# A change to a kernel

A Trainium2 kernel in raw Bass. Each change is traced through the code before it is run; then its result is given, and at the end why.

## The inputs

From the reference program:

~~~python
D_MODEL = 2048
BATCH = 1
SEQ = 256
DEPTH = 2
GRID_W = 64
CTX_LEN = 256
D_MLSTM = D_MODEL // 2
N_MLSTM_HEADS = 4
MLSTM_HEAD_DIM = D_MLSTM // N_MLSTM_HEADS
MLSTM_CHUNK = 64
QK_CONV = 3
N_DIR = 2
D_POOL = D_MODEL - D_MLSTM
POOL_WINDOWS = (2, 4, 8, 16)
N_POOL_GROUPS = len(POOL_WINDOWS)
POOL_GROUP_DIM = D_POOL // N_POOL_GROUPS
N_GATE = 2 * N_DIR * N_MLSTM_HEADS
N_IN_EVEN = 5 * D_MLSTM + N_GATE + 2 * D_POOL
EVEN_SPLITS = (D_MLSTM, 2 * D_MLSTM, 3 * D_MLSTM, 4 * D_MLSTM, 5 * D_MLSTM,
               5 * D_MLSTM + N_GATE, 5 * D_MLSTM + N_GATE + D_POOL)
D_SGU = D_MODEL
N_SGU_HEADS = 8
SGU_HEAD_DIM = D_SGU // N_SGU_HEADS
SGU_CHUNK = 128
N_IN_ODD = 3 * D_SGU
N_EVEN = (DEPTH + 1) // 2
N_ODD = DEPTH // 2
DEEPNORM_ALPHA = (2.0 * DEPTH) ** 0.25
DEEPNORM_BETA = (8.0 * DEPTH) ** -0.25
LN_EPS = 1e-5
DEPTH_2 = 1
PLE_DIM = 256
RMS_EPS = 1e-6
N_HEADS = 16
QK_NOPE_DIM = 128
QK_ROPE_DIM = 64
V_HEAD_DIM = 128
QK_HEAD_DIM = QK_NOPE_DIM + QK_ROPE_DIM
def setup_inputs(seed=0):
    out = dict(first_inputs(seed))
    for name, value in second_inputs(seed + 1).items():
        if name != "x":
            out[name + "_2"] = value
    return out
def setup_inputs(seed=0):
    import zlib
    import numpy as np
    out = dict(_drawn_inputs(seed))
    spreads = {}
    factors = {'ctx': 2.855,
     'conv_qk': 2.719,
     'b_igate': 64.0,
     'mh_norm_g': 5.963,
     'pool_scale': 4.221,
     'sgu_ln_g': 4.774,
     'sgu_ln_b': 7.933,
     'b_sp': 3.501,
     'b_gate_2': 8.0,
     'q_norm_2': 4.816,
     'kv_norm_2': 3.941,
     'b_rg_a_2': 64.0,
     'b_rg_x_2': 64.0,
     'ple_norm_2': 26.025,
     'conv_b_2': 5.63,
     'ffn_norm_2': 2.923}
    for name, (base, spread) in spreads.items():
        noise = np.random.default_rng([zlib.crc32(name.encode()), seed]).standard_normal(out[name].shape)
        drawn = base * np.exp(spread * noise) if base else spread * noise
        out[name] = __import__('jax').numpy.asarray(drawn.astype(out[name].dtype))
    for name, factor in factors.items():
        out[name] = (out[name] * factor).astype(out[name].dtype)
    return out
~~~

## The kernel

This version passes the check below. Parts that the changes do not touch are left out, as marked.

~~~python
from contextlib import ExitStack
import numpy as np
import concourse.bass as bass
from concourse import mybir
F32 = mybir.dt.float32
F32R = mybir.dt.float32r
U32 = mybir.dt.uint32
BF16 = mybir.dt.bfloat16
ALU = mybir.AluOpType
ACT = mybir.ActivationFunctionType
AX = mybir.AxisListType.X
P = 128
T = 256
D = 2048
# ... lines 15 to 17 left out
NBUF = 4
HALF = UNIT // 2
TILES = 4
# ... lines 21 to 24 left out
ROW = 64
PAD = 8
# ... lines 27 to 31 left out
TG = 8
GR = 4
NG = KC // GR
# ... lines 35 to 54 left out
STAGES = [
# ... lines 56 to 83 left out
    ("pq", "NNNN", 4, 1, "D"),
    ("sk", "P", 1, 0, "D"),
    ("peer_u0", "NNNN", I2 // 4, 1, "A"),
    ("peer_v0", "NNNN", I2 // 4, 0, "D"),
    ("peer_u1", "NNNN", I2 // 4, 1, "A"),
    ("peer_v1", "NNNN", I2 // 4, 0, "D"),
# ... lines 90 to 95 stand in the diff
    u = n = p = td = ta = t = 0
    out = {}
    for name, pattern, iters, tiles, eng in STAGES:
        s = Stage()
        s.name, s.pattern, s.iters, s.tiles, s.eng = name, pattern, iters, tiles, eng
        s.u0, s.n0, s.p0, s.t0, s.td, s.ta = u, n, p, t, td, ta
        s.npi, s.ppi = pattern.count("N"), pattern.count("P")
# ... lines 103 to 108 stand in the diff
        made = s.npi * iters * tiles
        t += made
        if eng == "A":
# ... lines 112 to 123 left out
def program(nc, A, out):
    with ExitStack() as ctx:
# ... lines 126 to 134 left out
        hb = [fixed(f"unit_hi{i}", [P, HALF], F32R) for i in range(NBUF)]
        lb = [fixed(f"unit_lo{i}", [P, HALF], F32R) for i in range(NBUF)]
# ... lines 137 to 139 left out
        mod = fixed("mod", [P, 96, 2], F32)
# ... lines 141 to 148 left out
        KB = 1024
        def zone(name, kb, shape, dt=F32):
            off = z0 + int(kb * KB)
            assert off + int(np.prod(shape[1:])) * 4 <= nc.sbuf_usable_end, (name, off)
            return place(name, shape, dt, off)
        bank = [ctx.enter_context(nc.psum_tensor(f"bank{i}", [P, 512], F32)) for i in range(8)]
        sems = {}
        def S(name):
            if name not in sems:
                sems[name] = ctx.enter_context(nc.semaphore(name))
            return sems[name]
        slot_loaded = [S(f"slot_loaded{i}") for i in range(RING)]
        hi_done, lo_done, half_done = S("hi_done"), S("lo_done"), S("half_done")
        plain_done = S("plain_done")
        tile_free = {"D": S("tile_free_dve"), "A": S("tile_free_act")}
        def V(name, i=0, n=1):
            return vec[:, VOFF[name] + i:VOFF[name] + i + n]
# ... lines 166 to 173 left out
        xl = [zone("xl_hi", 0, [P, KC, T], F32R), zone("xl_lo", 16, [P, KC, T], F32R)]
# ... lines 175 to 186 left out
        gq = zone("gate_q", 108, [64, 512])
        sigo = zone("sig_o", 32, [P, 8, T])
        y0 = zone("y0", 40, [P, KC, T])
# ... lines 190 to 201 stand in the diff
        hsq = zone("h_square", 117.25, [P, T])
        arow = zone("ada_rows", 0, [2, 2 * D])
        acc = zone("ada_acc", 110.25, [P, D])
# ... lines 205 to 262 left out
        SPLITS = {
# ... lines 264 to 270 left out
        def _(sp):
            sp.dma_start(cond[:], A["cond"]).then_inc(S("cond_in"), 16)
            def release(s, pos, it):
                if s.pattern[pos] == "N":
                    n = s.n0 + s.pattern[:pos].count("N")
                    sp.wait_ge(lo_done, 2 * (n + it * s.npi) + 2)
# ... lines 277 to 280 left out
            for s in ORDER:
# ... lines 282 to 296 left out
                if s.iters > 1:
                    assert L % RING == 0
                    with sp.Fori(1, s.iters) as it:
                        for pos in range(L):
                            load(s.u0 + pos + it * L, pos, it, False)
            for g in range(NG):
                sp.wait_ge(S("final"), g + 1)
                sp.dma_start(out[:, g * GR:(g + 1) * GR, :], h[:, g * GR:(g + 1) * GR, :]).then_inc(S("out_done"), 16)
# ... lines 305 to 311 stand in the diff
                    if b - a == 1:
                        body(a, False)
                        continue
                    with eng.Fori(a, b) as it:
                        body(it, False)
            body(s.iters - 1, True)
        @block.gpsimd
        def _(pool):
# ... lines 320 to 327 stand in the diff
            for s in ORDER:
                if s.npi:
                    def body(it, last):
                        for j in range(s.npi):
                            if j == 1 and isinstance(it, int) and it == 0:
                                split_lo(s.name)
                            n = s.n0 + j + it * s.npi
                            slot = (s.u0 + s.npos[j]) % RING
                            for f in range(2):
                                b = (2 * (s.n0 + j) + f) % NBUF
                                pool.wait_ge(hi_done, 2 * n + f + 1)
                                pool.tensor_tensor(lb[b][:], ring[slot][:, f * HALF:(f + 1) * HALF],
                                                   hb[b][:].bitcast(F32), ALU.subtract).then_inc(lo_done, 1)
# ... lines 341 to 347 left out
                    if s.name in ("peer_u0", "peer_u1"):
                        pool.wait_ge(S("gate_parts"), 1)
                        with pool.Fori(0, T // TG // 2) as it:
                            for k in range(2):
                                before = int(s.name[-1]) * (T // TG) + k + 1
                                pool.wait_ge(S("hot_2"), before + it * 2)
                                pool.wait_ge(S("g_done"), before + it * 2)
# ... lines 355 to 360 left out
        def _(pe):
            def moving_ready(name, g):
                before, done, n = SPLITS[name][3:]
                uses = before // NG
                if g < n:
# ... lines 366 to 372 stand in the diff
                    b = (2 * (s.n0 + j) + f) % NBUF
# ... lines 374 to 383 stand in the diff
                                mm = pe.matmul(bank[(s.t0 + tile[m]) % TILES][:, 0:T],
                                               w[b][:, (i % 8) * P:(i % 8 + 1) * P], mv[x][:, k, :],
                                               start=(k == 0 and w is hb and x == 0),
                                               stop=(k == per_tile - 1 and w is lb))
                    mm.then_inc(half_done, 1)
            def ada_sum(b):
                pe.wait_ge(plain_done, PLAN["out0"].p0 + KC if b == 3 else 2 * KC + KC * (b + 1))
                for c in range(KC):
                    mm = pe.matmul(bank[4][:, 64 + b * KC + c:65 + b * KC + c], (acc3 if b == 3 else acc)[:, c * P:(c + 1) * P],
                                   ones[:, 0:1], start=True, stop=True, skip_group_check=True)
                mm.then_inc(S("ada_sum"), 1)
            def run(name, movs=None, per_tile=KC, extra=None, mid=None):
                s = PLAN[name]
                if s.td:
                    pe.wait_ge(tile_free["D"], TILES + s.td)
                if s.ta:
                    pe.wait_ge(tile_free["A"], TILES + s.ta)
                def body(it, last):
                    j = 0
                    for pos, kind in enumerate(s.pattern):
                        if kind == "P":
                            continue
                        n_unit(s, movs, per_tile, it, j)
# ... lines 407 to 413 stand in the diff
                pe.wait_ge(slot_loaded[u % RING], 16 * (u // RING + 1))
                return ring[u % RING]
            def feature_sum(src, dst, ready, value, done):
                n = src.shape[1]
                for k in range(n):
                    if k % GR == 0 and (k == 0 or n == KC):
                        pe.wait_ge(S(ready), value + k // GR)
                    mm = pe.matmul(dst, ones, src[:, k, :], start=(k == 0), stop=(k == n - 1))
                mm.then_inc(S(done), 1)
            def acc_sum(dst, value, done):
                pe.wait_ge(S("h_acc"), value)
                pe.matmul(dst, ones, hacc[:], start=True, stop=True).then_inc(S(done), 1)
# ... lines 426 to 441 left out
            def v_transposes(j):
                pe.wait_ge(tile_free["D"], TILES + sv.td + 2 * (j + 1))
# ... lines 444 to 471 left out
            pe.wait_ge(tile_free["A"], TILES + PLAN["poolw"].ta)
            pe.wait_ge(tile_free["D"], TILES + PLAN["poolw"].td)
            for g in range(4):
                for j in range(2):
                    for k in range(2):
                        i = (g * 2 + k) * 2 + j
                        mv = upad[:, 2 * g + k, :].rearrange("p (r c) -> p r c", r=4)[:, :, PAD:PAD + ROW]
# ... lines 479 to 481 left out
            def gates_bc(i):
# ... lines 483 to 485 left out
                for r, row in enumerate((mrow, erow)):
                    pick = ident[0:64, 32 * d + hd:32 * d + hd + 1].to_broadcast([64, P])
                    mm = pe.matmul(bank[7][:, r * T:(r + 1) * T], pick, row[:], start=True, stop=True,
                                   skip_group_check=True)
# ... lines 490 to 499 left out
            def prob_value(i):
# ... lines 501 to 504 left out
                order = [(0, 0, T), (1, 0, T), (2, 0, T), (3, P, T)] if d == 0 else \
                        [(0, 0, T), (1, 0, T), (3, 0, T), (2, 0, P)]
                num, den = bank[2 * (i % 2)], bank[2 * (i % 2) + 1]
                for c in range(3):
                    for n, (t, a, b) in enumerate(order):
                        dst = den[:, a:b] if c == 2 else num[:, c * T + a:c * T + b]
                        lhs = ones if c == 2 else vv[:, t, hd * 256 + c * P:hd * 256 + (c + 1) * P]
                        mm = pe.matmul(dst, lhs, pt[i % 2][:, t, a:b], start=(n == 0), stop=(n == 3),
                                       skip_group_check=True)
# ... lines 514 to 527 left out
            for i in range(2 * NH + 2):
# ... lines 529 to 531 left out
                    scores(i // 2 + 1)
                if i < 2 * NH:
                    prob_value(i)
                if i >= 2:
                    head_sum((i - 2) // 2, i % 2)
            run("out0", [xl])
            acc_sum(bank[5][:, 0:T], 1, "ln0_sum")
            feature_sum(sq0, bank[6][:, 0:T], "ln0_in", 1, "ln0_sum")
            ada_sum(3)
            run("v1", [xl])
            acc_sum(bank[5][:, 0:T], 2, "lnv_sum")
            feature_sum(sq1, bank[6][:, 0:T], "lnv_in", 1, "lnv_sum")
            run("u1", [xl])
            pe.wait_ge(S("v1_norm"), NG)
            for g in range(8):
# ... lines 547 to 556 left out
            for c in range(KC):
# ... lines 558 to 560 left out
                for t in range(2):
                    pe.matmul(b[:, t * P:(t + 1) * P], vt1[:, t, c * P:(c + 1) * P], w[:, (c // 2) * P:(c // 2 + 1) * P],
                              start=True, stop=False, skip_group_check=True)
                    mm = pe.matmul(b[:, t * P:(t + 1) * P], ones[0:1, :],
                                   w[0:1, HALF + (c // 2) * P:HALF + (c // 2 + 1) * P], start=False, stop=True,
                                   skip_group_check=True)
# ... lines 567 to 591 left out
            pe.wait_ge(tile_free["D"], TILES + PLAN["ao"].td)
# ... lines 593 to 636 left out
            pe.wait_ge(tile_free["D"], TILES + PLAN["rg"].td)
            for c in range(KC):
# ... lines 639 to 641 left out
                ma = pe.matmul(b[:, 0:T], wa[:, c * P:(c + 1) * P], xcv[:, c, :], start=True, stop=True,
                               skip_group_check=True)
                mx_ = pe.matmul(b[:, T:2 * T], wx[:, c * P:(c + 1) * P], xcv[:, c, :], start=True, stop=True,
                                skip_group_check=True)
# ... lines 646 to 658 left out
            pe.wait_ge(tile_free["D"], TILES + PLAN["sk"].td)
# ... lines 660 to 674 left out
            for r in range(2):
# ... lines 676 to 695 left out
                pe.wait_ge(tile_free["A"], TILES + s.ta)
                pe.wait_ge(S("g_used"), (r + 1) * (T // TG) + 2)
                def body(it, first, r=r, s=s):
                    for j in range(4):
                        n = s.n0 + j + it * 4
                        pe.wait_ge(S("wr_ready"), r * I2 + j + 1 + it * 4)
                        for f in range(2):
                            b = (2 * (s.n0 + j) + f) % NBUF
                            pe.wait_ge(lo_done, 2 * n + f + 1)
                            for c in range(8):
                                cc = 8 * f + c
                                o = bank[cc // 2][:, (cc % 2) * T:(cc % 2 + 1) * T]
                                for w_, x in ((hb, 0), (hb, 1), (lb, 0)):
                                    mm = pe.matmul(o, w_[b][:, c * P:(c + 1) * P], wr[j % 2][:, x, :],
                                                   start=(first and j == 0 and cc % 2 == 0 and w_ is hb and x == 0),
                                                   stop=False, skip_group_check=True)
                            mm.then_inc(half_done, 1)
# ... lines 713 to 721 left out
        def _(act):
            def hi(n, place):
                slot, loads, n_static = place
                act.wait_ge(slot_loaded[slot], 16 * loads)
                for f in range(2):
                    b = (2 * n_static + f) % NBUF
                    act.wait_ge(half_done, 2 * n + f + 1)
                    act.activation(hb[b][:], ring[slot][:, f * HALF:(f + 1) * HALF], ACT.Copy).then_inc(hi_done, 1)
            def ahead(s, j, it, last):
                L = len(s.pattern)
                n = s.n0 + j + 1 + it * s.npi
                if j + 1 < s.npi:
                    u = s.u0 + s.npos[j + 1]
                    hi(n, (u % RING, u // RING + 1 + it * (L // RING), s.n0 + j + 1))
                elif not last:
                    u = s.u0 + s.npos[0]
                    hi(n, (u % RING, u // RING + 1 + (it + 1) * (L // RING), s.n0 + s.npi))
                else:
# ... lines 740 to 748 stand in the diff
            def root(ap):
                roots[0] += 1
                act.preload_act_table(ACT.Sqrt)
                act.wait_ge(S("var_ready"), roots[0])
                act.activation(ap, ap, ACT.Sqrt).then_inc(S("root_done"), 1)
            def run(name, evac=None, first=(), mid=None, table=None):
                s = PLAN[name]
                if table is not None:
                    act.preload_act_table(table)
# ... lines 758 to 770 stand in the diff
                return t[:, bass.ds(i, 1), :].rearrange("p a t -> p (a t)")
            act.wait_ge(S("cond_in"), 16)
            act.activation(flat(cond[:]), flat(cond[:]), ACT.Silu).then_inc(S("cond_ready"), 1)
            act.wait_ge(plain_done, 4)
            act.dma_start(vec[:], A["vec"]).then_inc(S("vec_in"), 16)
            act.dma_start(con[:], A["con"]).then_inc(S("con_in"), 16)
            act.dma_start(h[:], A["xT"]).then_inc(S("x_in"), 16)
            act.wait_ge(plain_done, 16)
            act.dma_start(tc_[:], A["ctxT"]).then_inc(S("ctx_in"), 16)
# ... lines 780 to 783 left out
            for b in (1, 3, 5, 7):
                act.activation(arow[:, b * 512:(b + 1) * 512], bank[b][0:2, :], ACT.Copy).then_inc(S("ada_rows"), 1)
# ... lines 786 to 793 left out
            def alpha_x(i):
                if i:
                    act.wait_ge(S("h1_ready"), 1)
                act.activation(flat(h[:]), flat(h[:]), ACT.Copy, scale=ALPHA).then_inc(S(f"ax{i}"), 1)
            run("k", first=(lambda: alpha_x(0),))
            run("q")
            act.wait_ge(tile_free["D"], TILES + PLAN["q"].td)
            act.activation(flat(kk[:]), flat(kk[:]), ACT.Silu).then_inc(S("k_silu"), 1)
            act.wait_ge(tile_free["D"], TILES + PLAN["o"].td)
            act.activation(flat(qq[:]), flat(qq[:]), ACT.Silu).then_inc(S("q_silu"), 1)
            run("o", lambda i, ps: act.activation(at_chunk(sigo, i), ps, ACT.Sigmoid), table=ACT.Sigmoid)
# ... lines 805 to 811 stand in the diff
                if i >= 3 and i % 2:
                    g = (i - 3) // 2
                    act.wait_ge(S("hc"), g + 1)
                    act.activation(flat(hq[:]), flat(hs[:, 2 * g:2 * g + 2, :]), ACT.Square
# ... lines 816 to 822 stand in the diff
            by_group(xl[0], tx, ACT.Copy, "xm1_tmp", 0, "xm1_hi")
            run("v1", first=(lambda: alpha_x(1),))
            by_group(sq1, vf, ACT.Square, "lnv_c", 0, "lnv_in")
# ... lines 826 to 839 left out
            act.dma_start(con2[:], A["con2"]).then_inc(S("con2_in"), 16)
# ... lines 841 to 844 left out
            for i, (a, b) in enumerate(((6, 10), (0, 6))):
                root(rstd[:])
                act.wait_ge(S("c_norm"), i + 1)
                act.activation(flat(cn[0][:, a:b, :]), flat(cr[:, a:b, :]), ACT.Copy).then_inc(S("cn_hi"), 1)
# ... lines 849 to 851 left out
            def o_hi(hd):
                act.wait_ge(S("att_o"), hd + 1)
                act.activation(oh[0][:, hd, :], bank[5 + hd % 2][:, 0:T], ACT.Copy).then_inc(S("o_hi"), 1)
# ... lines 855 to 868 left out
            for c in range(KC):
# ... lines 870 to 874 left out
                act.activation(xr[:, c, :], b[:, 0:T], ACT.Sigmoid, bias=V("b_ra", c)).then_inc(S("rg_r"), 1)
                if c >= 2:
                    act.wait_ge(S("ix_used"), c - 1)
                act.activation(rw[:, c % 2, :], b[:, T:2 * T], ACT.Sigmoid, bias=V("b_rx", c)).then_inc(S("rg_used"), 1)
# ... lines 879 to 909 left out
            for r in range(2):
# ... lines 911 to 913 left out
                def u_body(it, last, r=r, s=s):
                    for j in range(4):
                        ahead(s, j, it, last)
                        act.wait_ge(half_done, NBUF + 2 * (s.n0 + j + it * 4) + 2)
                        act.activation(at_chunk(W, j + it * 4), bank[(s.t0 + j) % TILES][:, 0:T],
                                       ACT.Gelu_apprx_tanh).then_inc(tile_free["A"], 1)
# ... lines 920 to 935 left out
                def v_body(it, last, r=r, s=s):
                    for j in range(4):
                        act.wait_ge(half_done, NBUF + 2 * (s.n0 + j + it * 4) - 2)
# ... lines 939 to 944 left out
            act.dma_start(pt_x[:], A["pT"]).then_inc(S("p_in"), 16)
            rms(3)
            act.wait_ge(S("p_in"), 16)
            act.activation(flat(pt_r[:, 0, :, :]), flat(pt_x[:]), ACT.Copy).then_inc(S("p_hi"), 1)
# ... lines 949 to 952 left out
        def _(dve):
            seq_sem = S("dve_seq")
            seq = [0, 0]
            def go(ins):
                seq[0] += 1
                return ins.then_inc(seq_sem, 1)
            def sync():
                dve.wait_ge(seq_sem, seq[1] + seq[0])
            def chunks(body, name=None):
                for c in range(KC):
# ... lines 963 to 978 stand in the diff
                while pos < len(s.pattern) and s.pattern[pos] == "P":
                    u, before = s.u0 + pos, s.pattern[:pos].count("P")
                    k = s.k0 + before + it * s.ppi
                    a = acc3 if s.name == "out0" else acc
                    dve.wait_ge(slot_loaded[u % RING], 16 * (u // RING + 1 + it * (len(s.pattern) // RING)))
                    dve.wait_ge(plain_done, s.p0 + before + it * s.ppi)
# ... lines 985 to 989 left out
            def ada_start(b):
                if b in (1, 2):
                    dve.wait_ge(S("ada_sum"), b)
                go(dve.memset(acc3[:] if b == 3 else acc[:], 0.0)); sync()
            def ada_only(name):
                s = PLAN[name]
                def body(it):
                    for j in range(s.npi):
                        ada(s, j, it)
                loop(s.iters, 0, body)
            def run(name, evac, per=0):
                s = PLAN[name]
                def body(it):
                    for j in range(s.npi):
                        ada(s, j, it)
                        for tl in range(s.tiles):
                            f = 1
                            if s.tiles > 2 or name == "uq":
                                f = ((tl + 1) * PER_TILE[name] - 1) // 8
# ... lines 1009 to 1017 stand in the diff
                if isinstance(i, int):
                    return t[:, i, a:b]
                return t[:, bass.ds(i, 1), a:b].rearrange("p a t -> p (a t)")
            def vcol(name, i):
                return V(name, i) if isinstance(i, int) else vec[:, bass.ds(VOFF[name] + i, 1)]
            def mcol(i, s):
                return mod[:, i, s:s + 1] if isinstance(i, int) else \
                    mod[:, bass.ds(i, 1), s:s + 1].rearrange("p a s -> p (a s)")
# ... lines 1026 to 1035 stand in the diff
                go(dve.tensor_scalar(w, z, 2.0, None, ALU.add)); sync()
                go(dve.reciprocal(w, w)); sync()
                go(dve.tensor_tensor(w, w, z, ALU.mult)); sync()
# ... lines 1039 to 1051 left out
            def layer_norm(x, total, sum_sem, centred, each, name, scaled=None):
# ... lines 1053 to 1056 left out
                dve.wait_ge(S(centred), NG)
# ... lines 1058 to 1066 left out
            def add_acc(x, s, i):
                dve.wait_ge(tile_free["D"], TILES + s.td + i)
                return dve.tensor_tensor(hacc[:], hacc[:], x, ALU.add)
            def add_square(x, s, i):
                sync()
                dve.wait_ge(tile_free["D"], TILES + s.td + i)
                go(dve.tensor_tensor(hsq[:], x, x, ALU.mult)); sync()
                return dve.tensor_tensor(hacc[:], hacc[:], hsq[:], ALU.add)
            def acc_done(s):
                dve.wait_ge(tile_free["D"], TILES + s.td + s.npi * s.iters * s.tiles)
                event("h_acc")
            def event(name):
                sync()
                dve.memset(tick[:], 0.0).then_inc(S(name), 1)
                dve.wait_ge(S(name), events.setdefault(name, 0) + 1)
                events[name] += 1
            events = {}
            for i, (sem_, n) in enumerate(((half_done, NBUF), (tile_free["D"], TILES), (tile_free["A"], TILES),
# ... lines 1085 to 1097 left out
            for x, s, tmp, name in ((h, 0, tl_, "x_in"), (tc_, 1, tc_, "ctx_in")):
                dve.wait_ge(S(name), 16)
                def body(c, x=x, s=s, tmp=tmp):
                    go(dve.tensor_scalar(at(tmp, c), at(x, c), mcol(16 + c, s), mcol(c, s), ALU.mult, ALU.add))
# ... lines 1102 to 1105 left out
            dve.wait_ge(half_done, NBUF + 2 * s.n0 + 2)
            for m in range(2):
# ... lines 1108 to 1111 left out
                dve.tensor_copy(gf[:, a:a + T], ps[64:128, 0:T]).then_inc(tile_free["D"], 1)
            dve.wait_ge(tile_free["D"], TILES + 2)
# ... lines 1114 to 1122 left out
            def v_step(i):
# ... lines 1124 to 1126 left out
                dve.wait_ge(half_done, NBUF + 2 * (sv.n0 + i) + 2)
                for m in range(2):
                    dve.tensor_copy(vst[:, j % 2, m, :], bank[(sv.t0 + 2 * j + m) % TILES][:, 0:T]
                                    ).then_inc(tile_free["D"], 1)
# ... lines 1131 to 1167 left out
            def k_body(it):
                for j in range(s.npi):
                    ada(s, j, it)
                    dve.wait_ge(half_done, NBUF + 2 * (s.n0 + j + it * s.npi) + 2)
                    for m in range(2):
                        conv3("conv_k", kk, it * s.npi + j, bank[(s.t0 + 2 * j + m) % TILES][:, 0:T], T - m * T
                              ).then_inc(tile_free["D"], 1)
# ... lines 1175 to 1180 left out
            dve.wait_ge(half_done, NBUF + 2 * PLAN["q"].n0)
# ... lines 1182 to 1185 left out
            dve.wait_ge(tile_free["D"], TILES + PLAN["zp"].td)
            dve.wait_ge(S("ada_sum"), 3)
            go(dve.tensor_tensor(mod[:, 32:80, 0], bank[4][:, 64:112], V("ada_b", 32, 48), ALU.add)); sync()
# ... lines 1189 to 1202 left out
            event("pooled")
            dve.wait_ge(plain_done, PLAN["poolw"].p0 + 1)
            dve.wait_ge(tile_free["A"], TILES + PLAN["poolw"].ta)
            for c in range(8):
# ... lines 1207 to 1212 stand in the diff
                num, den = bank[2 * (i % 2)], bank[2 * (i % 2) + 1]
                dve.wait_ge(S("num_done"), i + 1)
                go(dve.scalar_tensor_tensor(dn[:], den[:, 0:T], -1.0, ebc[i % 2][:], ALU.mult, ALU.max)); sync()
                go(dve.tensor_tensor(dn2[:], den[:, 0:T], dn[:], ALU.max)); sync()
                go(dve.reciprocal(dn[:], dn2[:])); sync()
                dst = hs[:, 2 * hd:2 * hd + 2, :] if d == 0 else ht[:]
# ... lines 1219 to 1224 left out
            def probs_args(i):
# ... lines 1226 to 1230 left out
                dve.tensor_copy(ebc[i % 2][:], bank[7][:, T:2 * T]).then_inc(S("bc_used"), 1)
# ... lines 1232 to 1271 left out
            for i in range(2 * NH + 3):
# ... lines 1273 to 1281 left out
                    head_centre((i - 3) // 2)
                if 2 <= i <= 2 * NH and i % 2 == 0:
# ... lines 1284 to 1292 stand in the diff
            dve.wait_ge(S("ax0"), 1)
            def residual(name, col):
                s = PLAN[name]
                acc_start()
                def evac(i, ps, _):
                    go(dve.scalar_tensor_tensor(at(h, i), ps, mcol(col + i, 0), at(h, i), ALU.mult, ALU.add)); sync()
                    return add_acc(at(h, i), s, i)
                run(name, evac, per=4)
                acc_done(s)
            ada_start(3)
            residual("out0", 32)
            def body(c):
                go(dve.tensor_scalar(tx[:, c, :], h[:, c, :], mcol(64 + c, 1), mcol(48 + c, 1), ALU.mult, ALU.add))
            layer_norm(h, (bank[5], bank[6]), "ln0_sum", "ln0_c", body, "xm1_tmp")
            lo_rest("v1")
            for c in range(KC):
                go(dve.tensor_scalar(h[:, c, :], h[:, c, :], V("pln_g", c), V("pln_b", c), ALU.mult, ALU.add))
            event("h1_ready")
            dve.wait_ge(S("ada_sum"), 4)
            go(dve.tensor_tensor(mod[:, 80:96, 0], bank[4][:, 112:128], V("ada_b", 80, 16), ALU.add)); sync()
            acc_start()
            def v1_evac(i, ps, _):
                go(dve.tensor_copy(at(vf, i), ps)); sync()
                return add_acc(at(vf, i), PLAN["v1"], i)
            run("v1", v1_evac, per=4)
            acc_done(PLAN["v1"])
            def body(c):
                go(dve.tensor_scalar(vf[:, c, :], vf[:, c, :], V("sgu_g", c), V("sgu_b", c), ALU.mult, ALU.add))
            layer_norm(vf, (bank[5], bank[6]), "lnv_sum", "lnv_c", body, "v1_norm")
# ... lines 1322 to 1334 left out
            dve.wait_ge(tile_free["A"], TILES + PLAN["wsp"].ta)
# ... lines 1336 to 1341 left out
            def body(c):
                go(dve.tensor_scalar(h[:, c, :], h[:, c, :], V("pln_g", 16 + c), V("pln_b", 16 + c), ALU.mult, ALU.add))
            layer_norm(h, (bank[5], bank[6]), "ln1_sum", "ln1_c", body, "h_ready")
            def normed(i, g, dst, name):
                dve.wait_ge(S("rms_sum"), i)
                inv_sqrt(rstd[:], bank[0 if i == 3 else 7][:, 0:T], D, RMS_EPS)
                def body(c):
                    go(dve.scalar_tensor_tensor(at(dst, c), at(h, c), vcol(g, c), rstd[:], ALU.mult, ALU.mult))
# ... lines 1350 to 1352 left out
            run("cc", lambda i, ps, _: dve.tensor_copy(at(cr, i), ps))
            dve.wait_ge(tile_free["D"], TILES + PLAN["uv"].td)
# ... lines 1355 to 1386 left out
            dve.wait_ge(tile_free["D"], TILES + PLAN["ao"].td)
# ... lines 1388 to 1448 left out
            def ga_mult(a, b):
                for c in range(a, b):
                    dve.wait_ge(tile_free["A"], TILES + PLAN["ga"].ta + c + 1)
# ... lines 1452 to 1466 left out
            dve.wait_ge(tile_free["A"], TILES + PLAN["gr"].ta)
# ... lines 1468 to 1471 left out
            dve.wait_ge(tile_free["A"], TILES + PLAN["ro"].ta)
# ... lines 1473 to 1476 left out
            dve.wait_ge(tile_free["D"], TILES + PLAN["wo"].td)
# ... lines 1478 to 1488 left out
            run("pq", lambda i, ps, _: dve.tensor_copy(at(pqq, i), ps))
# ... lines 1490 to 1514 left out
            for t in range(2):
# ... lines 1516 to 1522 left out
                dst = gg[:, t, 2, :, :]
# ... lines 1524 to 1561 left out
            for r in range(2):
# ... lines 1563 to 1578 left out
                dve.wait_ge(tile_free["A"], TILES + PLAN[f"peer_v{r}"].ta)
# ... lines 1580 to 1599 left out
                dve.wait_ge(half_done, NBUF + 2 * (s.n0 + s.npi * s.iters))
# ... lines 1601 to 1611 left out
            dve.wait_ge(tile_free["A"], TILES + PLAN["pp"].ta)
# ... lines 1613 to 1620 left out
def columns(v):
    return np.asarray(v).reshape(-1, P).T
def units(w, per=1):
# ... lines 1624 to 1629 stand in the diff
    c = {"ident": np.eye(P), "ones": np.ones((P, P)), "tri_u": np.triu(np.ones((P, P))),
         "tri_l": np.tril(np.ones((P, P))), "iota": np.tile(np.arange(P), (P, 1))}
    pos = np.arange(ROW)
    inv = []
    for w in (2, 4, 8, 16):
        low, high = np.maximum(pos - w // 2, 0), np.minimum(pos + (w - 1 - w // 2), ROW - 1)
# ... lines 1636 to 1648 left out
    return (np.concatenate([c[n] for n, _ in CON], 1).astype(np.float32),
            np.concatenate([c2[n] for n, _ in CON2], 1).astype(np.float32))
def layout(a):
    f = np.float32
    w = np.zeros((N_UNITS, P, UNIT), f)
    def put(name, ns, ps=None):
        s = PLAN[name]
        if ns is not None:
            at = [s.u0 + it * len(s.pattern) + p for it in range(s.iters) for p in s.npos]
            w[at[:len(ns)], :, :ns.shape[2]] = ns
        if ps is not None:
            at = [s.u0 + it * len(s.pattern) + p for it in range(s.iters)
                  for p, kind in enumerate(s.pattern) if kind == "P"]
            w[at, :, :ps.shape[2]] = ps
    ada = a["ada_w"].reshape(2, KC, P, 3, D).transpose(0, 3, 1, 2, 4).reshape(6, KC, P, D)
# ... lines 1664 to 1666 left out
    ada = ada.reshape(6 * KC, P, D)
# ... lines 1668 to 1673 left out
    left = 32
    cols = {"q": 0, "k": m, "v": 2 * m, "o": 3 * m, "zm": 4 * m, "up": gc + 16, "zp": gc + 16 + m}
    for name in ("v", "k", "q", "o", "zm", "up", "zp"):
        n = PLAN[name].ppi * PLAN[name].iters
        put(name, units(we[:, cols[name]:cols[name] + m]), ada[left:left + n] if n else None)
        left += n
# ... lines 1680 to 1697 stand in the diff
    put("ga", units(wi[:, o + 2 * D:o + 3 * D]))
    put("gr", units(wi[:, o + 3 * D:o + 4 * D]))
    ukv = a["w_ukv_2"][0].reshape(512, HEADS, 2, P)
    put("uk", units(ukv[:, :, 0].reshape(512, D), 4))
    put("uv", units(ukv[:, :, 1].reshape(512, D), 4))
    uq = a["w_uq_2"][0].reshape(768, HEADS, 192)
    uq = np.concatenate([uq[:, :, 0:128].reshape(768, -1), uq[:, :, 128:].reshape(768, -1)], 1)
    put("uq", units(uq, 2))
# ... lines 1706 to 1721 stand in the diff
        for d in range(2):
            gb[i, 32 * d:32 * d + 4] = a[name][0, d]
    v = {"ada_b": a["ada_b"], "pln_g": a["post_ln_g"], "pln_b": a["post_ln_b"],
# ... lines 1725 to 1746 left out
~~~

## The check

Each version is built for the chip and then run in the instruction-level simulator with its race detector on. The run must end, and the outputs must be finite and agree with the reference within bounds. A version can fail by a data race, a semaphore race, a deadlock, NaN or inf, wrong values, a read of memory that it has not written, or a refusal by the build. The simulator fills memory that was never written with NaN and refuses most reads of bytes that still belong to an earlier tile. The race detector takes semaphore waits and drains, with what follows from them, as order. Queue order serves between TensorE's matmuls and transposes, except in the row-tile case below; on another engine it does not order a compute instruction's write after an earlier compute instruction's read, whatever the distance. It also counts as data races, when nothing orders them, two engines on one PSUM bank and 32-partition quadrant, reads included; two matmuls from different row tiles of one tiling mode into one bank and quadrant; and two Pool instructions in which different Q7 cores both read or both write the same 16 partitions, the cores being counted from each operand's start partition. A wait on an engine's compute instruction covers its earlier compute instructions. Most reads of SBUF or PSUM bytes last written under another tensor's name are refused, padding included.

## Change 1, to the kernel above

~~~diff
--- before.py
+++ after.py
@@ -90,6 +90,10 @@
     ("pg", "NNNN", 4, 1, "A"),
     ("pp", "NN", 1, 8, "D"),
 ]
+LEAD = ("out0", "v1", "out1", "cc", "ro", "wo", "pq", "pg")
+FIRST = {"out0": (2, 3, 0, 1)}
+def group_order(name):
+    return FIRST.get(name, (0, 1, 2, 3))
 class Stage:
     pass
 def plan():
@@ -103,6 +107,7 @@
         s.k0 = (p if p < 80 else p - 1) % KC
         s.npos = [i for i, k in enumerate(pattern) if k == "N"]
         s.base = s.ta if eng == "A" else s.td
+        s.lead = name in LEAD
         u += len(pattern) * iters
         n += s.npi * iters
         p += s.ppi * iters
@@ -190,12 +195,12 @@
         silm, silp = y0[:, 0:8, :], y0[:, 8:16, :]
         upad = zone("u_pad", 56, [P, 8, 4 * ROWP])
         ps_ = [zone("pool_a", 106, [P, 8, ROWP]), zone("pool_b", 108.5, [P, 8, ROWP])]
-        pt = [zone("probs0", 0, [P, 4, T]), zone("probs1", 4, [P, 4, T])]
-        hs = zone("h_sum", 8, [P, 8, T])
-        ebc = [zone("ebc0", 16, [P, T]), zone("ebc1", 17, [P, T])]
-        dn = zone("dn", 18, [P, T])
-        dn2 = zone("dn2", 19, [P, T])
-        ht = zone("h_tmp", 20, [P, 2, T])
+        pt = [zone("probs0", 56, [P, 4, T]), zone("probs1", 60, [P, 4, T])]
+        hs = zone("h_sum", 98, [P, 8, T])
+        ebc = [zone("ebc0", 112, [P, T]), zone("ebc1", 113, [P, T])]
+        dn = zone("dn", 114, [P, T])
+        dn2 = zone("dn2", 115, [P, T])
+        ht = zone("h_tmp", 64, [P, 2, T])
         hq = zone("h_sq", 106, [P, 2, T])
         hr = zone("h_rstd", 108, [P, 4, T])
         hacc = zone("h_acc", 116.25, [P, T])
@@ -305,7 +310,7 @@
             sp.wait_ge(S("out_done"), 16 * NG)
         def iterations(eng, s, body, mid=None, peel=0):
             if s.iters > 1:
-                cuts = sorted({0, peel, s.iters - 1} | (set() if mid is None else {mid[0]}))
+                cuts = sorted({0, s.iters - 1} | set(range(1, peel + 1)) | (set() if mid is None else {mid[0]}))
                 for a, b in zip(cuts, cuts[1:]):
                     if mid is not None and a == mid[0]:
                         mid[1]()
@@ -320,8 +325,8 @@
             def split_lo(name):
                 if name in SPLITS:
                     pair, src, hi_name, before, done, n = SPLITS[name]
-                    for g in range(n):
-                        pool.wait_ge(S(hi_name), before + g + 1)
+                    for i, g in enumerate(group_order(name)[:n]):
+                        pool.wait_ge(S(hi_name), before + i + 1)
                         pool.tensor_tensor(flat(pair[1][:, g * GR:(g + 1) * GR, :]), flat(src[:, g * GR:(g + 1) * GR, :]),
                                            flat(pair[0][:, g * GR:(g + 1) * GR, :]).bitcast(F32), ALU.subtract
                                            ).then_inc(S(done), 1)
@@ -366,7 +371,24 @@
                     pe.wait_ge(S(done), uses * n + g + 1)
                 else:
                     pe.wait_ge(S(done + "_dve"), uses * (NG - n) + g - n + 1)
+            def lead_unit(s, mv, j):
+                n = s.n0 + j
+                moving_ready(s.name, j)
+                for f in range(2):
+                    b = (2 * n + f) % NBUF
+                    pe.wait_ge(lo_done, 2 * n + f + 1)
+                    for i in range(8 * f, 8 * f + 8):
+                        k = GR * group_order(s.name)[j] + i // 4
+                        for w, x in ((hb, 0), (hb, 1), (lb, 0)):
+                            mm = pe.matmul(bank[(s.t0 + i % 4) % TILES][:, T:2 * T],
+                                           w[b][:, (i % 8) * P:(i % 8 + 1) * P], mv[x][:, k, :],
+                                           start=(j == 0 and i < 4 and w is hb and x == 0),
+                                           stop=(j == 3 and i >= 12 and w is lb), skip_group_check=True)
+                    mm.then_inc(half_done, 1)
             def n_unit(s, movs, per_tile, it, j):
+                if s.lead and isinstance(it, int) and it == 0 and j < 4:
+                    lead_unit(s, movs[0], j)
+                    return
                 n_tiles = s.tiles // len(movs)
                 n = s.n0 + j + it * s.npi
                 for f in range(2):
@@ -374,10 +396,10 @@
                     pe.wait_ge(lo_done, 2 * n + f + 1)
                     for i in range(8 * f, min(8 * f + 8, n_tiles * per_tile)):
                         t, k = i // per_tile, i % per_tile
-                        if s.name in SPLITS and isinstance(it, int) and it == 0 and j == 0 and k % GR == 0:
+                        if s.name in SPLITS and not s.lead and isinstance(it, int) and it == 0 and j == 0 and k % GR == 0:
                             moving_ready(s.name, k // GR)
                         tile = [(j * n_tiles + t) * len(movs) + m for m in range(len(movs))]
-                        if k == 0:
+                        if k == 0 and not (s.lead and isinstance(it, int) and it * s.npi + j < 8):
                             pe.wait_ge(tile_free[s.eng], s.base + tile[-1] + 1 + it * (s.npi * s.tiles))
                         for w, x in ((hb, 0), (hb, 1), (lb, 0)):
                             for m, mv in enumerate(movs):
@@ -407,7 +429,7 @@
                         if extra is not None:
                             extra(it, j)
                         j += 1
-                iterations(pe, s, body, mid, 1 if name in SPLITS else 0)
+                iterations(pe, s, body, mid, 2 if s.lead else 1 if name in SPLITS else 0)
             def slot_wait(name, i=0):
                 s = PLAN[name]
                 u = s.u0 + i
@@ -740,9 +762,9 @@
                     u = first_n_after(s)
                     if u is not None :
                         hi(n, (u % RING, u // RING + 1, s.n0 + s.npi * s.iters))
-            def by_group(dst, src, func, ready, before, done):
-                for g in range(NG):
-                    act.wait_ge(S(ready), before + g + 1)
+            def by_group(dst, src, func, ready, before, done, order=(0, 1, 2, 3), a=0, b=NG):
+                for i, g in list(enumerate(order))[a:b]:
+                    act.wait_ge(S(ready), before + i + 1)
                     act.activation(flat(dst[:, g * GR:(g + 1) * GR, :]), flat(src[:, g * GR:(g + 1) * GR, :]), func
                                    ).then_inc(S(done), 1)
             roots = [0]
@@ -758,13 +780,18 @@
                 def body(it, last):
                     for j in range(s.npi):
                         ahead(s, j, it, last)
-                        if evac is not None:
+                        if evac is not None and s.lead and isinstance(it, int) and it == 0:
+                            if j == 3:
+                                act.wait_ge(half_done, NBUF + 2 * (s.n0 + 3) + 2)
+                                for i in range(4):
+                                    evac(i, bank[(s.t0 + i) % TILES][:, T:2 * T]).then_inc(tile_free["A"], 1)
+                        elif evac is not None:
                             act.wait_ge(half_done, NBUF + 2 * (s.n0 + j + it * s.npi) + 2)
                             i = j + it * s.npi
                             evac(i, bank[(s.t0 + j) % TILES][:, 0:T]).then_inc(tile_free["A"], 1)
                         if first and isinstance(it, int) and it == 0 and j < len(first):
                             first[j]()
-                iterations(act, s, body, mid, 1 if first else 0)
+                iterations(act, s, body, mid, 1 if first or s.lead else 0)
             def at_chunk(t, i):
                 if isinstance(i, int):
                     return t[:, i, :]
@@ -805,7 +832,11 @@
             run("zm", lambda i, ps: act.activation(at_chunk(silm, i), ps, ACT.Silu), table=ACT.Silu)
             run("up")
             run("zp", lambda i, ps: act.activation(at_chunk(silp, i), ps, ACT.Silu), table=ACT.Silu)
+            y0_order = group_order("out0")
+            by_group(xl[0], y0, ACT.Copy, "y0", 0, "y0_hi", y0_order, 0, 2)
             for i in range(2 * NH + 3):
+                if i == 7:
+                    by_group(xl[0], y0, ACT.Copy, "y0", 0, "y0_hi", y0_order, 2, 3)
                 if i < 2 * NH:
                     act.wait_ge(S("args"), i + 1)
                     act.activation(flat(pt[i % 2][:]), flat(pt[i % 2][:]), ACT.Exp, scale=-1.0).then_inc(S("gexp"), 1)
@@ -816,7 +847,7 @@
                                    ).then_inc(S("hn_sq"), 1)
                 if i >= 4 and i % 2 == 0:
                     root(hr[:, (i - 4) // 2, :])
-            by_group(xl[0], y0, ACT.Copy, "y0", 0, "y0_hi")
+            by_group(xl[0], y0, ACT.Copy, "y0", 0, "y0_hi", y0_order, 3, 4)
             run("out0")
             by_group(sq0, h, ACT.Square, "ln0_c", 0, "ln0_in")
             root(rstd[:])
@@ -963,16 +994,16 @@
                     body(c)
                     if name is not None and c % GR == GR - 1:
                         event(name)
-            def loop(n, per, body):
-                if n == 1:
-                    body(0)
+            def loop(n, per, body, first=0):
+                if n - first == 1:
+                    body(first)
                     return
                 start = seq[0]
-                with dve.Fori(0, n) as it:
-                    seq[1] = it * per
+                with dve.Fori(first, n) as it:
+                    seq[1] = (it - first) * per
                     body(it)
                 assert seq[0] - start == per, (seq[0] - start, per)
-                seq[0] = start + n * per
+                seq[0] = start + (n - first) * per
                 seq[1] = 0
             def ada(s, j, it):
                 pos = s.npos[j] + 1
@@ -1009,9 +1040,16 @@
                             if tl == 0 or s.tiles > 2 or name == "uq":
                                 dve.wait_ge(half_done, NBUF + 2 * (s.n0 + j + it * s.npi) + f + 1)
                             i = j * s.tiles + tl + it * (s.npi * s.tiles)
+                            if s.lead and isinstance(it, int) and it == 0 and j < 4:
+                                if j == 3:
+                                    for q in range(4):
+                                        evac(q, bank[(s.t0 + q) % TILES][:, T:2 * T], q).then_inc(tile_free["D"], 1)
+                                continue
                             evac(i, bank[(s.t0 + j * s.tiles + tl) % TILES][:, 0:T], j * s.tiles + tl
                                  ).then_inc(tile_free["D"], 1)
-                loop(s.iters, per, body)
+                if s.lead and s.iters > 1:
+                    body(0)
+                loop(s.iters, per, body, 1 if s.lead and s.iters > 1 else 0)
             def at(t, i, a=None, b=None):
                 w = t.shape[2]
                 a, b = 0 if a is None else a, w if b is None else b
@@ -1026,10 +1064,10 @@
             def lo(pair, src, hi_name, value, done):
                 dve.wait_ge(S(hi_name), value)
                 dve.tensor_tensor(pair[1], src, pair[0].bitcast(F32), ALU.subtract).then_inc(S(done), 1)
-            def lo_rest(name):
+            def lo_rest(name, a=0, b=NG):
                 pair, src, hi_name, before, done, n = SPLITS[name]
-                for g in range(n, NG):
-                    dve.wait_ge(S(hi_name), before + g + 1)
+                for i, g in list(enumerate(group_order(name)))[a or n:b]:
+                    dve.wait_ge(S(hi_name), before + i + 1)
                     dve.tensor_tensor(group(pair[1], g), group(src, g), group(pair[0], g).bitcast(F32), ALU.subtract
                                       ).then_inc(S(done + "_dve"), 1)
             def log1p(z, w, w2, acc):
@@ -1207,6 +1245,8 @@
                 go(dve.scalar_tensor_tensor(silp[:, c, :], bank[c // 2][:, (c % 2) * T:(c % 2 + 1) * T],
                                             V("pool_s", c), silp[:, c, :], ALU.mult, ALU.mult))
             event("yp_done")
+            event("y0")
+            event("y0")
             tri = {0: C("tri_u"), 1: C("tri_l")}
             def h_math(i):
                 hd, d = i // 2, i % 2
@@ -1284,9 +1324,9 @@
                     head_gate((i - 2) // 2)
                 if i >= 4 and i % 2 == 0:
                     head_out((i - 4) // 2, value)
-            for g in range(2):
-                event("y0")
-            lo_rest("out0")
+                if i == 8:
+                    lo_rest("out0", 2, 3)
+            lo_rest("out0", 3, 4)
             go(dve.tensor_tensor(mod[:, 64:80, 1], mod[:, 64:80, 0], V("pln_g", 0, KC), ALU.mult))
             go(dve.tensor_tensor(mod[:, 48:64, 1], mod[:, 64:80, 0], V("pln_b", 0, KC), ALU.mult)); sync()
             go(dve.tensor_tensor(mod[:, 48:64, 1], mod[:, 48:64, 1], mod[:, 48:64, 0], ALU.add)); sync()
@@ -1624,6 +1664,9 @@
     k, n = w.shape
     a = w.reshape(k // P, P, n // P // per, per, P).transpose(2, 1, 3, 0, 4)
     return a.reshape(n // P // per, P, -1)
+def lead_units(w, order=(0, 1, 2, 3)):
+    a = w.reshape(NG, GR, P, -1, P)[list(order), :, :, 0:4]
+    return np.concatenate([a.transpose(0, 2, 1, 3, 4).reshape(NG, P, -1), units(w)[4:]])
 def feature_major(x):
     return np.ascontiguousarray(np.asarray(x).reshape(x.shape[0], -1, P).transpose(2, 1, 0))
 def constants():
@@ -1680,18 +1723,18 @@
     assert left == 80
     pw = a["pool_w"][0].reshape(4, 2, P, 2, P).transpose(2, 0, 1, 3, 4).reshape(1, P, -1)
     put("poolw", None, pw)
-    put("out0", units(a["w_out_even"][0]), ada[left:])
+    put("out0", lead_units(a["w_out_even"][0], group_order("out0")), ada[left:])
     wo = a["w_in_odd"][0]
     put("u1", units(wo[:, 0:D]))
-    put("v1", units(wo[:, D:2 * D]))
+    put("v1", lead_units(wo[:, D:2 * D]))
     put("z1", units(wo[:, 2 * D:]))
     sp = np.concatenate([a["w_sp"][0].transpose(2, 0, 1).reshape(P, -1),
                          np.broadcast_to(a["b_sp"][0].reshape(1, -1), (P, 8 * P))], 1)
     put("wsp", None, sp[None])
-    put("out1", units(a["w_out_odd"][0]))
+    put("out1", lead_units(a["w_out_odd"][0]))
     wi = a["w_in_2"][0]
     kr = wi[:, 1280:1344]
-    put("cc", units(np.concatenate([wi[:, 0:1280], kr, kr], 1)))
+    put("cc", lead_units(np.concatenate([wi[:, 0:1280], kr, kr], 1)))
     o = 1344
     put("xr", units(wi[:, o:o + D]))
     put("yr", units(wi[:, o + D:o + 2 * D]))
@@ -1706,16 +1749,16 @@
     put("ao", units(a["w_attn_o_2"][0]))
     put("rg", None, np.stack([a["w_rg_a_2"][0].transpose(1, 0, 2).reshape(P, -1),
                               a["w_rg_x_2"][0].transpose(1, 0, 2).reshape(P, -1)]))
-    put("ro", units(a["w_rnn_o_2"][0]))
-    put("wo", units(a["w_out_2"][0]))
-    put("pq", units(a["w_peer_q_2"][0]))
+    put("ro", lead_units(a["w_rnn_o_2"][0]))
+    put("wo", lead_units(a["w_out_2"][0]))
+    put("pq", lead_units(a["w_peer_q_2"][0]))
     put("sk", None, a["peer_subkeys_2"][0].reshape(16, NKEY, P).transpose(2, 0, 1).reshape(1, P, -1))
     pu = a["peer_u_2"][0].reshape(NKEY, NKEY, KC, P).transpose(1, 3, 2, 0).reshape(NKEY, P, -1)
     pv = a["peer_v_2"][0].reshape(NKEY, NKEY, D).transpose(1, 0, 2)
     for r in range(2):
         put(f"peer_u{r}", pu[r * I2:(r + 1) * I2])
         put(f"peer_v{r}", pv[r * I2:(r + 1) * I2])
-    put("pg", units(a["w_ple_gate_2"][0]))
+    put("pg", lead_units(a["w_ple_gate_2"][0]))
     put("pp", units(a["w_ple_proj_2"][0], 8))
     gb = np.zeros((2, P), f)
     for i, name in enumerate(("b_igate", "b_fgate")):
~~~

### Trace

1. The hunks, in order.
   - `LEAD`, `FIRST`, `group_order`: eight stages get a new first-four-unit form. `out0` visits groups 2, 3, 0, 1.
   - `s.lead` is a new flag.
   - `pt`, `hs`, `ebc`, `dn`, `dn2`, `ht` move from 0–22 KiB to 56–66, 98–106 and 112–116 KiB.
   - `iterations`: `peel=2` now cuts at both 1 and 2.
   - `split_lo` follows the group order.
   - `lead_unit`: PE writes `bank[(s.t0 + i % 4) % TILES][:, T:2 * T]`.
   - `n_unit`: the `tile_free` wait is dropped for lead units numbered below 8.
   - ACT `by_group` takes an order and a range; ACT and DVE `run` evacuate four tiles at j == 3.
   - The `y0` copies are spread over the head loop, and two `y0` events move earlier.
   - `loop` takes `first`; `lo_rest` takes a range; `lead_units` repacks the weights.

2. Weight packing. `lead_units` reshapes to (4 groups, 4 k, P, n, P), keeps tiles 0..3 and transposes to (g, P, k, n, P). Column block i of unit j is thus k = 4·order[j] + i // 4, tile i % 4. REDACTED For `out0`, j = 0, i = 5: k = 9, tile 1 on both sides. The values agree.

3. Accumulation flags. Does a start clear another open group? In `lead_unit`, `start` holds for j = 0, i = 0..3 with `hb`, x = 0, once in each of four distinct banks. Later matmuls in j = 0..3 go without start into the same columns T:2T, where the bits are set, so they add. Unit 4 starts at columns 0:T of bank t0 and clears the bank's bits, but tile 0 took its last matmul in unit 3 (i = 12). Only bits are cleared, so its sums remain. The numbers hold.

4. Entry to a lead stage. Could j = 0 meet an older evacuation? `run` on PE waits `tile_free["D"] >= TILES + s.td` and the same for A, so all earlier tiles have left. That closes the entry as far as those tiles go.

5. Units 4 to 7. With `peel=2` and iters 4, the cuts are 0, 1, 2, 3, so iteration 1 runs with an integer `it`. For a four-N pattern such as `pq`, iteration 1, j = 0 is unit 4: `it * s.npi + j` = 4 < 8, so the guard `if k == 0 and not (s.lead and isinstance(it, int) and it * s.npi + j < 8)` skips the wait. The old wait was `tile_free >= s.base + 0 + 1 + 4` = base + 5. With TILES = 4 credits that meant that tile 0 was evacuated. Tile 4 goes to `bank[(s.t0 + tile[m]) % TILES][:, 0:T]`, whose bank index is t0 % 4.

6. The matching reader in a DVE stage. At j == 3 DVE waits `half_done >= NBUF + 2*(n0+3) + 2`, then runs `evac(q, bank[(s.t0 + q) % TILES][:, T:2 * T], q)` for q = 0..3. q = 0 reads bank t0, 128 partitions, columns 256:512. Unit 4 writes the same bank and quadrants at columns 0:256. The columns differ, so no bytes are lost by plain overlap, but the Trainium skill's PSUM page makes bank × quadrant the unit of collision, disjoint columns included. Does anything order the read before the write?

7. The remaining waits of unit 4 on PE come down to `lo_done >= 2n + f + 1`. Pool's subtraction waits on `hi_done >= 2n + f + 1`. ACT's `hi` waits on `slot_loaded` and `half_done >= 2n + f + 1`; less the NBUF = 4 credits, that is half f of unit n−2, for unit 4 a half of unit 2. For the slot, SP's N release waits on `lo_done` of an older unit. In `pq`, pattern `"NNNN"` with no P units, no link of this chain passes through a DVE evacuation of tiles 0..3. PE finishes unit 3, DVE is released by that `half_done`, and PE goes straight to unit 4. Reader and writer share only the predecessor, and nothing orders them.

8. Could `out0` be protected by its P units? A P slot's release may wait on `plain_done`, incremented by DVE. Its pattern and RING are left out. DVE's `ada(s, 3, 0)` comes before the four evacuations in the same body, so only increments from iteration 1 onward would cover them. `v1` and the later lead stages do not need that question: `put("v1", lead_units(...))` has no P part. Its evacuation is slow besides: `go(dve.tensor_copy(at(vf, i), ps)); sync()` and then an add per tile, while unit 4 can have its lo half ready.

9. The ACT-evacuated form, `pg` (`"NNNN", 4, 1, "A"`). At j == 3, `ahead(s, 3, ...)` issues `hi` for unit 4 first. Then comes `act.wait_ge(half_done, NBUF + 2 * (s.n0 + 3) + 2)` and the four reads. Unit 4's `hi_done` precedes the reads, so PE may write bank t0 while ACT reads it. The same fault occurs there.

10. Unit 8. `it * s.npi + j` = 8 restores the wait: base + 9, five evacuations, so tile 4 is out before its 0:T half is reused. The gap covers units 4..7 only.

11. The `y0` chain. Two early events make `y0` = 2, and ACT copies groups 2 and 3 of `y0` into `xl[0]` (8–16 KiB), which the moved `pt` no longer occupies. At i == 7 ACT waits for 3, which should come from `head_out(1)` at DVE i = 6; its root is issued by ACT at i = 6. At DVE i == 8, `lo_rest("out0", 2, 3)` waits for the third `y0_hi`, issued by ACT at i = 7. No cycle appears. The event inside `head_out` is in left-out lines.

12. Moved zones. `ebc`, `dn`, `dn2` at 112–116 KiB lie inside `ada_acc` (110.25–118.25). DVE waits `ada_sum >= 3` before the head work, and `out0` uses `acc3`, so that reuse is ordered. `pt` lies over `u_pad`, whose PE reads are before `plain_done` of `poolw`, waited by DVE before the `silp` products. `hs` at 98–106 has left-out neighbours, so nothing is claimed there.

13. DVE counts. `body(0)` adds `per` to `seq[0]`; the loop from 1 sets `seq[1] = (it - 1) * per` and ends with `start + 3 * per`. For four units with one `go` each, per = 4 holds, the four evacuations at j = 3 included.

14. Weighing. Arithmetic, packing, counts and the `y0` order hold on the printed lines. The removed `tile_free` wait leaves a PE write and a DVE read (an ACT read in `pg`) on one bank and quadrant unordered, on every schedule as far as happens-before goes. The race detector should report it at the first lead stage without another link, `out0` or `v1`, before any output is compared. The forecast is a PSUM bank conflict.

Verdict before the run: it fails with a data race (chance of passing: 7 in 100).

### Result

The version failed with a data race.

~~~text
PsumBankConflict: PSUM bank conflict (core 0): PE WRITE(bank2) and the earlier DVE READ(bank2) both use PSUM bank 2, partitions 0-31, and nothing orders them: the earlier instruction is DVE instruction #456 and engine PE is only synchronized with DVE instructions through #453.
Prior Instruction I-26179 : DVE TensorScalarPtr wait:S[half_done]>=126 out=[dt.float32@resid_61_set:[[4096, 128], [1, 256]]] in=[dt.float32@bank2_set+256:[[512, 128], [1, 256]], dt.float32@mod_64_set+64:[[192, 128], [1, 1]], dt.float32@resid_61_set:[[4096, 128], [1, 256]]] op0=AluOpType.mult reverse0=False op1=AluOpType.add reverse1=False apply_transpose=False is_tensor_scalar_addr=False is_scalar_tensor_tensor=True is_tensor_tensor_scan=False negate_second_output=False  update:S[dve_seq]++1
Current Instruction I-8365 :  PE Matmult wait:S[lo_done]>=123 out=[dt.float32@bank2_set:[[512, 128], [1, 256]]] in=[dt.float32r@xl_hi_72_set:[[4096, 128], [1, 256]], dt.float32r@unit_hi2_55_set:[[1024, 128], [1, 128]]] start_tensor_calc=True stop_tensor_calc=False tile_size=(128, 128) tile_position=(0, 0) 
~~~

## Trying a fix

Steps 5 to 7 found this fault. In `out0`, `half_done>=126` sets `n0` to 57 and `lo_done>=123` is unit 61, the fifth. DVE #456 is `evac(0)` on bank 2; PE is ordered only through #453. The `< 8` guard must go, for `pg` too.

~~~diff
--- before.py
+++ after.py
@@ -400,5 +400,5 @@
                             moving_ready(s.name, k // GR)
                         tile = [(j * n_tiles + t) * len(movs) + m for m in range(len(movs))]
-                        if k == 0 and not (s.lead and isinstance(it, int) and it * s.npi + j < 8):
+                        if k == 0:
                             pe.wait_ge(tile_free[s.eng], s.base + tile[-1] + 1 + it * (s.npi * s.tiles))
                         for w, x in ((hb, 0), (hb, 1), (lb, 0)):
~~~

Unit 4 now waits for base + 5, which with the four credits means that tile 0 has been read from its bank; units 5 to 7 follow with tiles 1 to 3. The four evacuations need only units 0 to 3, and `ahead` for unit 4 needs only unit 2, so no cycle appears. Lead units return before the wait. The main risk is a second fault in the moved zones or in later lead stages, whose neighbours are left out. Chance of passing: 77 in 100.

The patched version passed the check.

The passing run bears out the fault, and the restored wait cures it; the patched version was not run on a chip. Each of units 4 to 7 now waits for the evacuation of the leading tile in its own bank, and may still overlap the evacuations of later tiles. On the printed lines the second cut of `peel=2` served only the removed guard and can go; that was not run. "must go" is too strong: separate banks would serve. "need only units 0 to 3" is false for `out0`: `ada(s, j, it)` also waits on P units. "needs only unit 2" leaves out the `slot_loaded` wait in `hi`.

## Why change 1 failed

The deciding rule, on the Trainium skill's PSUM page, is that two engines on one bank and quadrant must be ordered even at disjoint columns. Before the change the `tile_free` wait held each write until the bank's previous tile had been evacuated. On a chip an overlap raises `PSUM_COLLISION` and can corrupt the read, by the same page.

The trace in hindsight. The forecast was right. Steps 5 to 7 decided it.

Step 11 is false in "which the moved `pt` no longer occupies": the old `pt` filled 0–8 KiB, and 8–16 KiB belonged to the old `hs`.

Step 8 left `out0` open on unprinted lines; the message settles that its P units gave no protection. Step 11's event in `head_out` and step 12's neighbours of `hs` also rested on left-out lines. The race of the ACT form in `pg` (step 9) was not reached, since the run stopped in `out0`; in the patched version the restored wait on `tile_free["A"]` covers that form too.

To carry over. When a change drops a buffer-free wait because new tiles use other columns, check whether another engine may still access the same PSUM bank and quadrant. Disjoint columns give no order, so semaphore waits or drains, with what follows from them, a different bank or a different quadrant must separate the two.
